# A change to a kernel

A Trainium2 kernel in Tile. Each change is traced through the code before it is run; then its result is given, and at the end why.

## The inputs

From the reference program:

~~~python
D_MODEL = 1024
BATCH = 1
SEQ = 1024
DEPTH = 1
DEC_BATCH = 1
DEC_SEQ = 512
PAST_LEN = 128
M_HEADS = 4
M_HEAD_DIM = 256
M_WIDTH = M_HEADS * M_HEAD_DIM
M_CHUNK = 128
M_CONV = 3
A_PATTERNS = ((128, 1), (512, 4), (2048, 16))
N_GROUPS = 3
A_HEADS = 8
A_HEAD_DIM = 64
A_WIDTH = A_HEADS * A_HEAD_DIM
A_QBLOCK = 64
N_BUCKETS = 32
MAX_DISTANCE = 1024
EPS = 1e-6
N_BRANCHES = 2
IN_SPLITS = (2 * M_WIDTH, M_WIDTH, M_WIDTH, M_WIDTH, 2 * M_HEADS, 2 * M_HEADS,
             3 * N_GROUPS * A_WIDTH, A_WIDTH, N_BRANCHES * D_MODEL)
IN_COLS = sum(IN_SPLITS)
kernel_name = "hybrid_mlstm_dilated_attn_encoder"
_drawn_inputs = setup_inputs
def setup_inputs(seed: int = 0) -> dict:
    key = jax.random.key(seed)
    ks = jax.random.split(key, 14)
    f32 = jnp.float32
    nrm = lambda k_, shape: jax.random.normal(k_, shape, f32)
    return {
        "x_prompt": nrm(ks[0], (BATCH, SEQ, D_MODEL)),
        "x_sample": nrm(ks[1], (DEC_BATCH, DEC_SEQ, D_MODEL)),
        "pre_norm_w": 1.0 + 0.1 * nrm(ks[2], (DEPTH, D_MODEL)),
        "w_in": nrm(ks[3], (DEPTH, D_MODEL, IN_COLS)) * D_MODEL ** -0.5,
        "m_conv_w": nrm(ks[4], (DEPTH, M_CONV, 2 * M_WIDTH)) * M_CONV ** -0.5,
        "m_conv_b": 0.01 * nrm(ks[5], (DEPTH, 2 * M_WIDTH)),
        "m_igate_b": 0.1 * nrm(ks[6], (DEPTH, 2, M_HEADS)),
        "m_fgate_b": jnp.linspace(3.0, 6.0, M_HEADS, dtype=f32)[None, None, :] + 0.1 * nrm(ks[7], (DEPTH, 2, M_HEADS)),
        "m_head_norm_w": 1.0 + 0.1 * nrm(ks[8], (DEPTH, M_HEADS, M_HEAD_DIM)),
        "w_proj_m": nrm(ks[9], (DEPTH, M_WIDTH, D_MODEL)) * M_WIDTH ** -0.5,
        "w_proj_a": nrm(ks[10], (DEPTH, A_WIDTH, D_MODEL)) * A_WIDTH ** -0.5,
        "w_out": nrm(ks[11], (DEPTH, D_MODEL, D_MODEL)) * D_MODEL ** -0.5,
        "post_norm_w": 1.0 + 0.1 * nrm(ks[12], (DEPTH, D_MODEL)),
        "rel_bias_table": 0.5 * nrm(ks[13], (N_BUCKETS, N_GROUPS, A_HEADS)),
    }
def setup_inputs(seed=0):
    import zlib
    import numpy as np
    out = dict(_drawn_inputs(seed))
    spreads = {}
    factors = {'m_conv_b': 8.0, 'm_igate_b': 42.989}
    for name, (base, spread) in spreads.items():
        noise = np.random.default_rng([zlib.crc32(name.encode()), seed]).standard_normal(out[name].shape)
        drawn = base * np.exp(spread * noise) if base else spread * noise
        out[name] = __import__('jax').numpy.asarray(drawn.astype(out[name].dtype))
    for name, factor in factors.items():
        out[name] = (out[name] * factor).astype(out[name].dtype)
    return out
~~~

## The kernel

This version passes the check below. Parts that the changes do not touch are left out, as marked.

~~~python
import itertools
import math
from contextlib import ExitStack
import numpy as np
import concourse.bass as bass
import concourse.tile as tile
from concourse import mybir
from concourse.masks import make_identity
import concourse._compat as _compat
def _quiet(msg, *args, **kwargs):
    kwargs.pop("level", None)
_compat.warn_once_per_call_stack = _quiet
_compat.log.warn_once_per_call_stack = _quiet
bass.log.warn_once_per_call_stack = _quiet
F32 = mybir.dt.float32
F32R = mybir.dt.float32r
AF = mybir.ActivationFunctionType
OP = mybir.AluOpType
DRAM = bass.MemoryType.DRAM
PSUM = bass.MemoryType.PSUM
P = 128
D = 1024
KT = D // P
BLK = 512
# ... lines 25 to 31 stand in the diff
EL = 512
LOG1P = [1.0 / ((2 * k + 1) * 4 ** k) for k in range(1, 9)]
OW = 132
VS, NV = 430, 2580
RING = 1024
VW = 322
U_MQ, U_MK, U_MV, U_MO, U_MZ = 0, 8, 16, 24, 32
U_AQ, U_AK, U_AV = 40, 52, 64
U_AZ, U_GA, U_GB = 76, 80, 88
B11, T2, B21, T3, T1, T4, B22 = range(7)
def _buckets(rel):
    nb = NB // 2
    exact = nb // 2
    n = np.abs(rel)
# ... lines 46 to 48 left out
def _one_hot():
    m = np.zeros((len(CASES), NB, EL), np.float32)
    off = np.arange(EL) - 255
    for i, (g, step) in enumerate(CASES):
# ... lines 53 to 55 left out
class Tokens:
    def __init__(self, dram, S, x, y, name):
        self.S, self.x, self.y, self.n, self.nblk, self.name = S, x, y, S // P, S // BLK, name
        t = lambda shape, what, dt=F32: dram.tile(shape, dt, name=f"{what}_{name}")
        self.qk = t([16, P, S], "qk")
        self.vs = t([2, S, D], "vs")
        self.G = t([8, P, S], "G")
        self.aqk = t([2, 24, P, S], "aqk")
        self.av = t([S, 1536], "av")
# ... lines 65 to 68 left out
        self.og = t([S, 3, 4, OW], "og")
class Rot:
    def __init__(self, net, bufs):
        self.net, self.at = net, 0
        self.bufs = [{F32R: b, F32: b.bitcast(F32)} for b in bufs]
        for i, b in enumerate(self.bufs):
            for x in b.values():
                net.owner[id(x)] = (self, i)
    def __call__(self, dt=F32):
        i = self.at % len(self.bufs)
        self.at += 1
        self.net.flush(lambda p: p[3] == (self, i))
        return self.bufs[i][dt]
# ... lines 82 to 84 left out
class Fill:
# ... lines 86 to 91 left out
    def load(self):
        more = 2
        while (len(self.ready) < min(self.base + len(self.net.wsplit), self.taken + self.ahead, len(self.srcs))
               and (more or len(self.ready) < self.taken)):
            if any(self.net.wsplit[0][0] is x for x in self.net.retired):
# ... lines 97 to 116 left out
    def stage(self, steps, shares):
# ... lines 118 to 135 left out
class Net:
# ... lines 137 to 141 left out
        self.defer, self.mixed, self.rows = False, set(), {}
        self.queued, self.pace = [], 1
        self.side = self.nc.sync
        self.lows = None
        self.scans, self.state, self.held, self.sum = [], [], [], None
        self.low_part = None
        self.retired = []
        self.narrow, self.acc, self.direct = {}, [None, None], {}
    def pool(self, stack, name, bufs, side, space=None):
# ... lines 151 to 161 left out
    def put(self, key, out, src, of, queue=None, lag=None):
        if self.defer:
            self.pending.append((self.clock + (lag or self.lag), key, (out, src), self.owner.get(id(of))))
        else:
            (queue or self.nc.sync).dma_start(out, src)
    def flush(self, which):
        now = [p for p in self.pending if which(p)]
        self.pending = [p for p in self.pending if not which(p)]
        for _, _, x, _ in now:
            self.nc.sync.dma_start(*x)
# ... lines 172 to 178 left out
    def queue(self, group, *load):
        self.queued.append((group, load))
# ... lines 181 to 185 left out
    def fetch(self, key, out, src, queue=None):
        self.flush(lambda p: p[1] == key)
        return (queue or self.nc.sync).dma_start(out, src)
    def take(self, name, dt=F32R, cols=2048):
        width = 2064 if name == "V0b" else 2112 if name[0] == "V" else 2048
        return self.arena.tile([P, width], F32R, name=name, bufs=1)[:, :cols].bitcast(dt)
# ... lines 192 to 222 left out
        nc.scalar.activation(junk, xt, AF.Square, accum_out=r[:, 0:1])
# ... lines 224 to 244 left out
    def constants(self, pool):
        nc, a = self.nc, self.a
        self.ident = pool.tile([P, P], F32, name="ident")
# ... lines 248 to 257 left out
    def bias_tables(self, sb, ps, dram):
# ... lines 259 to 273 left out
        self.erow = dram.tile([8 * m, EL], F32, name="erow")
# ... lines 275 to 278 left out
    def combos(self, ps, H, xt, r, junk, pw, plus, minus, again, diag):
        nc = self.nc
        part = lambda i, j: [x[:, j * BLK:(j + 1) * BLK] for x in xt[i]]
        a0, b0, a1, b1 = part(0, 0), part(0, 1), part(1, 0), part(1, 1)
# ... lines 283 to 296 left out
        def norm(i, t, j):
            if i and j and t % 2 == 0:
                two = r[4 + t // 2].rearrange("p (a b) -> p a b", a=3)
# ... lines 300 to 313 left out
        def put(m, k):
            if m == T4 and k == 0:
                again()
            p = banks.pop((B21, k)) if m == B22 else ps.tile([P, BLK], F32, name="d")
            banks[m, k] = p
            begun = m in turned
            for t in range(4) if begun else ():
                nc.tensor.matmul(p[:, t * P:(t + 1) * P], turned[m][t][:, k * P:(k + 1) * P], self.ident, is_transpose=True,
                                 start=t == 0, stop=True, skip_group_check=True)
            for of, one in others.get(m, ()):
                for x in range(2):
                    nc.tensor.matmul(p, one, H[x][of][:, k], start=not begun, stop=True, skip_group_check=True)
                    begun = True
            hi, lo = H[0][m][:, k], H[1][m][:, k]
            nc.scalar.activation(hi, p, AF.Copy)
            if m not in (B21, B22):
                self.low = nc.vector.tensor_sub(lo, p, hi.bitcast(F32))
                return None
            def rest():
                nc.tensor.matmul(p, minus, hi, start=False, stop=True, skip_group_check=True)
                nc.scalar.activation(lo, p, AF.Copy)
            return rest
# ... lines 336 to 343 left out
    def value_group(self, g, T, H, sb, us, co, ps, late=None, begin=None, u3=None, more=None, turn=None):
# ... lines 345 to 348 left out
        def split(x, at=None, parts=1):
# ... lines 350 to 368 left out
        def product(m, w, turns=(), outer=False, onto=None):
# ... lines 370 to 373 left out
            for i in range(4):
                for j in range(4):
                    t, k = (j, i) if outer else (i, j)
                    ts = slice(t * P, (t + 1) * P)
# ... lines 378 to 381 left out
        def out(t, blk, jc, c):
            r = slice(blk * BLK + t * P, blk * BLK + (t + 1) * P)
            c0 = 2 * VW * g + VW * jc
# ... lines 385 to 402 left out
        add = nc.vector.tensor_add
        if g == 0:
# ... lines 405 to 471 left out
            held = []
# ... lines 473 to 555 left out
    def pair_weights(self, ua, ub, sb):
# ... lines 557 to 559 left out
        for u in (ua, ub):
# ... lines 561 to 563 left out
            ws.append(w)
        at = [sb.tile([P, 2, 2, BLK], F32R, name="phla", bufs=2) for _ in range(2)]
        a1 = self.pair_split(ws[0], at[0])
# ... lines 567 to 569 left out
        s12 = self.pair_split(s, at[1])
        self.nc.gpsimd.tensor_sub(ws[1][:, 0], ws[0][:, 0], ws[1][:, 0])
        return (*ws, a1, s12, s, bs, us), last
    def unit_pair(self, weights, H, sb, cp, ps):
# ... lines 574 to 586 left out
        nc.scalar.activation(u2, m1, AF.Copy)
# ... lines 588 to 602 left out
    def conv_unit(self, u, T, raw, w, edges=True):
        nc, S = self.nc, T.S
# ... lines 605 to 608 left out
        nc.scalar.activation(y, raw[:, 0:S], AF.Identity, scale=cw[:, 0:1], bias=cw[:, 3:4])
        for i in (1, 2):
            nc.vector.scalar_tensor_tensor(y, raw[:, i:i + S], cw[:, i:i + 1], y, op0=OP.mult, op1=OP.add)
        nc.scalar.activation(th, y, AF.Tanh, scale=1.0 if u < U_MK else 16.0)
        nc.vector.scalar_tensor_tensor(y, th, 1.0, y, op0=OP.add, op1=OP.mult)
        self.put(("qk", T.S, u), T.qk[u], y, y)
    def silu(self, c, g, w):
        nc = self.nc
        th = w()
        nc.scalar.activation(th, c, AF.Tanh, scale=0.5)
        if g is None:
            g = th
            nc.vector.scalar_tensor_tensor(g, th, 1.0, c, op0=OP.add, op1=OP.mult)
        else:
            nc.vector.scalar_tensor_tensor(g, th, 1.0, g, op0=OP.add, op1=OP.mult)
        return g
    def gated(self, T, i, g):
        nc = self.nc
        nc.scalar.activation(g, g, AF.Copy, scale=self.hnw[:, i:i + 1])
        self.put(("G", T.S, i), T.G[i], g, g, nc.scalar)
# ... lines 629 to 634 stand in the diff
            parts = [(hi[:, :S - 64], lo[:, :S - 64], c[:, 64:]), (hi[:, S - 64:], lo[:, S - 64:], c[:, :64])]
        elif not keys and S // dil > P:
            by = lambda z: z.rearrange("p (r i) -> p r i", r=dil)
            x, n = c.rearrange("p (i r) -> p r i", r=dil), S // dil - 64
            parts = [(by(hi)[:, :, :n], by(lo)[:, :, :n], x[:, :, 64:]), (by(hi)[:, :, n:], by(lo)[:, :, n:], x[:, :, :64])]
        else:
            by = lambda z: z.rearrange("p (r i) -> p r i", r=dil)
            parts = [(by(hi), by(lo), c.rearrange("p (i r) -> p r i", r=dil))]
        for h, _, x in parts:
            nc.scalar.activation(h, x, AF.Copy, scale=1.0 if keys else 0.125)
        for h, l, x in parts:
            nc.vector.scalar_tensor_tensor(l, x, 1.0 if keys else 0.125, h.bitcast(F32), op0=OP.mult, op1=OP.subtract)
        self.put(("aqk", T.S, j), T.aqk[0, j], hi.bitcast(F32), hi)
        self.put(("aqk", T.S, j), T.aqk[1, j], lo.bitcast(F32), lo)
    def short_input(self, ps, xt):
        nc = self.nc
        nc.vector.memset(ps.tile([P, BLK], F32, name="d")[0:1, 0:1], 0.0)
        self.hT = [[self.take(f"H{2 * q + i}").rearrange("p (k t) -> p k t", k=4) for i in range(2)] for q in range(2)]
# ... lines 653 to 658 left out
    def unit(self, u, use):
        def make(weights):
            w = weights()
            ps = self.dense()
            for k in range(KT):
                c = slice(k * P, (k + 1) * P)
# ... lines 665 to 670 left out
    def value_units(self, T):
        nc = self.nc
        groups = NV // VS
        def put(t, lo, hi, ps):
            ts = slice(t * P, (t + 1) * P)
            if lo == 0:
                nc.scalar.activation(self.gates_of(T, t), ps[:, 0:16].rearrange("p (j h) -> p j h", h=4), AF.Copy)
            a0, a1 = max(lo, 16), min(hi, 16 + D)
            if a0 < a1:
                parts, x = [self.sw(F32R) for _ in range(2)], ps[:, a0 - lo:a1 - lo]
                h, l = (z[:, :a1 - a0] for z in parts)
                self.held = self.held[-3:] + [nc.scalar.activation(h, x, AF.Copy)]
                nc.vector.tensor_sub(l, x, h.bitcast(F32))
                for i, z in enumerate((h, l)):
                    self.put(("vs", T.S), T.vs[i, ts, a0 - 16:a1 - 16], z.bitcast(F32), parts[i], lag=1)
            a0 = max(lo, 16 + D)
            if a0 < hi:
                z = self.sw()
                self.held = self.held[-3:] + [nc.scalar.activation(z[:, :hi - a0], ps[:, a0 - lo:hi - lo], AF.Copy)]
                self.put(("av", T.S), T.av[ts, a0 - 16 - D:hi - 16 - D], z[:, :hi - a0], z, lag=1)
        def make(weights):
            fill = weights.__self__
            w, p = {}, {}
            for slot in range(8 * groups + 2):
                if slot == 1:
                    x = [self.take(x) for x in ("X0", "X1")]
# ... lines 697 to 699 left out
                for i in (slot // 2 - 1, slot // 2):
# ... lines 701 to 708 left out
                    wk, ts = w[g, kp], slice(t * P, (t + 1) * P)
# ... lines 710 to 721 left out
    def short_units(self, T):
# ... lines 723 to 743 left out
        def att(j):
# ... lines 745 to 764 left out
        T.gall = pool.tile([P, P], F32, name=f"gall{T.S}")
        self.nc.gpsimd.memset(T.gall, 0.0)
    def gate_tile(self, T, pool):
        T.col = pool.tile([P, 3, 64], F32, name=f"col{T.S}")
        T.gb = pool.tile([P, 1], F32, name=f"gb{T.S}")
        self.nc.sync.dma_start(T.gb, self.a[f"gb{T.n}"])
    def lanes(self, T, sb, bank, apart=False):
# ... lines 772 to 782 left out
        nc.scalar.activation(e, e, AF.Exp, scale=-1.0)
# ... lines 784 to 802 left out
        nc.vector.tensor_tensor_scan(cm, zero, u, NEG, op0=OP.add, op1=OP.max)
# ... lines 804 to 856 left out
        nc, S, n, b = self.nc, T.S, T.n, h % 2
# ... lines 858 to 877 left out
    def mlstm(self, T, fill, steps, first, banks, lead, after, beside=()):
        nc = self.nc
        S, n = T.S, T.n
# ... lines 881 to 883 left out
        self.lag = 2 if n > 4 else 3
        with ExitStack() as stack:
            sb = self.pool(stack, "ml" + T.name, 2, "right")
            ps = self.ml_ps = self.pool(stack, "ml_ps" + T.name, 2, "right", PSUM)
            bank = {"a": lambda: ps.tile([P, 4, P], F32, name="a"), "num": lambda: ps.tile([P, 512], F32, name="num"),
# ... lines 889 to 891 left out
            st = [sb.tile([P, n, P], F32, name=f"st{i}", bufs=1) for i in range(2)]
# ... lines 893 to 918 left out
            def rows(m, d):
                h, j = divmod(m, n // 2)
                if h < 4:
                    c0 = 2 * j if d == 0 else n - 2 - 2 * j
# ... lines 923 to 960 left out
            def core(k):
# ... lines 962 to 1015 left out
                nc.gpsimd.tensor_scalar(r[:, 1:2], r[:, 0:1], 16.0 / 256, 16 * EPS, op0=OP.mult, op1=OP.add)
                self.pooled = nc.gpsimd.tensor_tensor(r[:, 3:4], r[:, 1:2], self.mhalf[:, :1], op=OP.pow)
                nc.scalar.activation(hn, hs, AF.Copy, scale=r[:, 3:4])
                def turn():
                    self.need(("G", h))
                    ph = psum("a")
                    ym = self.ym_of()
                    for ct in range(2):
                        nc.tensor.transpose(ph[:, ct], hn[:, ct * P:(ct + 1) * P], self.ident)
                    y = ym.rearrange("p (c s) -> p c s", c=2)
                    nc.vector.tensor_mul(y, ph[:, :2], G[:, :, cs])
                    self.put(("ym", S, h), T.ym[2 * h:2 * h + 2, :, cs].rearrange("c p s -> p c s"), y, ym, lag=1)
                turns[k] = turn
            def load_G(h):
                for c in range(2):
                    self.queue(("G", h), ("G", S, 2 * h + c), G[:, c], T.G[2 * h + c])
            self.need(("qk", 0))
            for d in range(2):
                rows(0, d)
# ... lines 1035 to 1041 left out
            for k, (h, i, d) in enumerate(rounds):
# ... lines 1043 to 1052 left out
                if coming is not None and next(coming, coming) is coming:
                    coming = None
                if k % 4 < 2:
                    rows(k // 4 + 1, k % 4)
# ... lines 1057 to 1067 left out
                    next(beside, None)
            self.scans = []
            self.rest()
            for k in sorted(turns):
                self.tick()
                fill(1)
                turns[k]()
                for _ in range(2):
                    next(beside, None)
            self.close()
    def att_load(self, T, u):
        nc = self.nc
        g, pr = divmod(u, 4)
        S, n, dil = T.S, T.n, min(DILS[g], T.n)
# ... lines 1082 to 1087 stand in the diff
            q, v = half(self.qs, u), half(self.avs, u // 2)
            keys = lambda: [x for z in [self.take(f"V{u % 2}a")] for x in (z[:, :2 * S], z[:, 2 * S:])]
        else:
            if pr % 2 == 0:
                self.avs = self.take(f"K{u // 2 % 2}", F32)
            q, v = self.take(f"Q{u % 2}"), self.avs
            keys = lambda: [self.take(f"V{u % 2}{x}") for x in "ab"]
        q = q.rearrange("p (a s) -> p a s", a=2)
        v = v.rearrange("p (n c) -> p n c", c=256)
        qd, kd = T.aqk[:, u], T.aqk[:, u + 12]
        if wide:
            kk = self.narrow.get((T, "wide", u % 2)) or [x.rearrange("p (h s) -> p h s", h=2) for x in keys()]
            for hh, rows in enumerate((A, B)):
                self.queue(("att", u), ("aqk", S, u), q[rows, hh].bitcast(F32), qd[0, rows])
                self.queue(("att", u), ("aqk", S, u), q[(B, A)[hh], hh].bitcast(F32), qd[1, rows])
                other = (B, A)[hh]
                for i, to in ((0, A), (0, B), (1, rows)):
                    self.queue(("att", u), ("aqk", S, u + 12), kk[i][to, hh].bitcast(F32), kd[i, rows])
                if (T, "wide", u % 2) not in self.narrow:
                    self.zeros.append(lambda x=kk[1][other, hh]: nc.gpsimd.memset(x.bitcast(F32), 0.0))
            self.narrow[T, "wide", u % 2] = kk
            k = [x[:, hh] for x in kk for hh in range(2)]
        else:
            new = (T, u % 2) not in self.narrow
            if new:
                self.narrow[T, u % 2] = [x.rearrange("p (n b s) -> p n b s", n=n, b=2) for x in keys()]
            k = self.narrow[T, u % 2]
            self.queue(("att", u), ("aqk", S, u), q.bitcast(F32), qd.rearrange("a p s -> p a s"))
            for side, rows in enumerate((A, B)):
                for i in range(2):
                    if new:
                        nc.gpsimd.memset(k[i][rows, :, 1 - side].bitcast(F32), 0.0)
                    self.queue(("att", u), ("aqk", S, u + 12), k[i][rows, :, side].bitcast(F32), kd[i, rows].rearrange("p (n s) -> p n s", s=P))
        if pr % 2 == 0:
            c0 = 512 * g + 256 * (pr // 2)
            x = S // dil // P
            for r in range(dil):
# ... lines 1125 to 1133 stand in the diff
        W = 256 if wide else P
        q, k, v = qkv
        c0 = 128 * (pr % 2)
        def table(c):
            b = bias()[:, :2 * W].rearrange("p (h w) -> p h w", h=2)
            j = 8 * CASES.index((g, dil)) + 2 * pr
            for hh in range(2):
                e = self.erow[j + hh]
                self.queue(("table", u), None, b[:, hh],
                           bass.AP(tensor=e.tensor, offset=e.offset + 257 - c - W, ap=[[1, P], [1, W]]))
            return b[:, :, ::-1]
        by_four = n > 4
        og = T.og[:, g, pr]
        tiles, H = [], 64
        early, late = slice(H, P), slice(0, H)
        b0 = table(-H if wide else 0)
        if g == 0:
            for a in range(n - 1):
                tiles.append((P * a, P * a, (a, a + 1), b0, [(0, P, H + P * a, 1)], False))
            tiles.append((S - P, 0, (0, n - 1), b0, [(0, H, S - H, 1), (H, H, 0, 1)], True))
        elif wide:
            for r in range(dil):
                tiles.append((r * L, r * L, (2 * r, 2 * r + 1), b0, [(0, P, r + dil * H, dil)], False))
                tiles.append((r * L + P, r * L, (2 * r, 2 * r + 1), b0, [(0, H, r + dil * (L - H), dil), (H, H, r, dil)], True))
        else:
            for t in range(n):
                tiles.append((t * P, t * P, (t,), b0, [(0, P, t, dil)], False))
        def stages(turned, slot, batch, qp, kp, kt, bt, dst, ends):
            nk = 1 if ends else len(kt)
            W = nk * P
            pair = slice(kt[0], kt[-1] + 1, max(kt[-1] - kt[0], 1))
            qs = slice(qp, qp + P)
            ts = {}
            def products():
                lg = self.bank("lg")
                if wide:
                    ts["lg"] = [lg[:, 0], lg[:, 1]]
                    for hh in range(2):
                        for z in (k[hh], k[2 + hh]):
                            nc.tensor.matmul(lg[:, hh], q[hh][:, qs], z.rearrange("p (n j) -> p n j", j=P)[:, pair],
                                             start=z is k[hh], stop=z is not k[hh])
                else:
                    kk = [z[:, kt[0]].rearrange("p a j -> p (a j)") for z in k]
                    ts["lg"] = [lg[:, 0, :P], lg[:, 0, P:2 * P]]
                    self.mm3(lg[:, 0], (q[0][:, qs], q[1][:, qs]), kk, True, True)
            def softmax():
                ls = ts["ls"] = sb.tile([P, 2, 256], F32, name="ls", bufs=3)[:, :, :W]
                if not by_four:
                    ot = ts["ot"] = self.ot()
                else:
                    if slot == 0:
                        batch["of"] = self.ot()
                    ot = batch["of"].rearrange("p (t w) -> p t w", w=OW)[:, slot]
                nm = sb.tile([P, 2], F32, name="nm", bufs=3)
                blocks = [(late, slice(P, 2 * P), slice(0, P)), (early, slice(0, P), slice(P, 2 * P))]
                for hh in range(2):
                    for rows, of, by in blocks if ends else [(slice(0, P), slice(0, W), slice(0, W))]:
                        nc.vector.tensor_tensor_reduce(out=ls[rows, hh], in0=ts["lg"][hh][rows, of], in1=bt[rows, hh, by], scale=1.0,
                                                       scalar=NEG, op0=OP.add, op1=OP.max, accum_out=ot[rows, 130 + hh:131 + hh])
                nc.vector.tensor_scalar(nm, ot[:, 130:132], -1.0, None, op0=OP.mult)
                for hh in range(2):
                    self.held = self.held[-3:] + [nc.scalar.activation(ls[:, hh], ls[:, hh], AF.Exp, bias=nm[:, hh:hh + 1],
                                                                      accum_out=ot[:, 128 + hh:129 + hh])]
            def turn():
                pp = self.bank("pt")
                for hh in range(2):
                    for x in range(nk):
                        nc.tensor.transpose(pp[:, hh * nk + x], ts["ls"][:, hh, x * P:(x + 1) * P], self.ident)
                pt = ts["pt"] = sb.tile([P, 4, P], F32, name="pts", bufs=5 if by_four else 2)[:, :2 * nk]
                batch[slot] = (pt, kt, ends, dst)
                if turned:
                    last = nc.scalar.activation(pt, pp[:, :2 * nk], AF.Copy)
                else:
                    last = nc.vector.tensor_copy(pt, pp[:, :2 * nk])
                self.held = self.held[-3:] + [last]
            def output():
                pt, ot = ts["pt"], ts["ot"]
                po = self.bank("o").rearrange("p a b -> p (a b)")
                vh = lambda x, hh: v[:, x, c0 + hh * 64:c0 + hh * 64 + 64]
                if ends:
                    for hh in range(2):
                        nc.tensor.matmul(po[:, hh * P:hh * P + P], pt[:, hh], vh(pair, hh), start=True, stop=True)
                    by = po[:, :2 * P].rearrange("p (h x e) -> p h x e", h=2, x=2)
                    for x, rows in enumerate((early, late)):
                        last = nc.scalar.activation(ot[rows, :128].rearrange("p (h e) -> p h e", h=2), by[rows, :, x], AF.Copy)
                else:
                    for hh in range(2):
                        for x in range(nk):
                            nc.tensor.matmul(po[:, hh * 64:hh * 64 + 64], pt[:, hh * nk + x], vh(kt[x], hh), start=x == 0,
                                             stop=x == nk - 1)
                    last = nc.scalar.activation(ot[:, :128], po[:, :128], AF.Copy)
                self.held = self.held[-3:] + [last]
                for p0, cnt, row, stp in dst:
                    self.put(("og", S), og[row:row + (cnt - 1) * stp + 1:stp], ot[p0:p0 + cnt], ot)
            def columns():
                if slot < 3:
                    return
                po = self.bank("o").rearrange("p a b -> p (a b)")
                vh = lambda x, hh: v[:, x, c0 + hh * 64:c0 + hh * 64 + 64]
                for t in range(4):
                    pt, kt, ends, _ = batch[t]
                    of = lambda hh, a, b: po[hh * 64:hh * 64 + 64, t * P + a:t * P + b]
                    for x in range(len(kt)):
                        for hh in range(2):
                            if ends:
                                a, b = ((H, P), (0, H))[x]
                                nc.tensor.matmul(of(hh, a, b), vh(kt[x], hh), pt[:, hh, a:b], start=True, stop=True)
                            else:
                                nc.tensor.matmul(of(hh, 0, P), vh(kt[x], hh), pt[:, hh * len(kt) + x], start=x == 0,
                                                 stop=x == len(kt) - 1)
                oT = batch["oT"] = sb.tile([P, BLK], F32, name="oT", bufs=2)
                self.held = self.held[-3:] + [nc.scalar.activation(oT, po, AF.Copy)]
            def back():
                if slot < 3:
                    return
                pb = self.bank("pt")
                for t in range(4):
                    nc.tensor.transpose(pb[:, t], batch["oT"][:, t * P:(t + 1) * P], self.ident)
                of = batch["of"]
                ot = of.rearrange("p (t w) -> p t w", w=OW)
                self.held = self.held[-3:] + [nc.scalar.activation(ot[:, :, :P], pb, AF.Copy)]
                b = batch["at"]
                if g == 0:
                    m = 4 if b < n - 4 else 3
                    to = [(og[H + P * b:H + P * (b + m)].rearrange("(a p) w -> p a w", p=P), ot[:, :m])]
                    if m == 3:
                        to += [(og[S - H:], ot[late, 3]), (og[:H], ot[early, 3])]
                elif wide:
                    by = og.rearrange("(i r) w -> i r w", r=dil)[:, b // 2:b // 2 + 2]
                    to = [(by[H:L - H], ot[:, 0::2]), (by[L - H:], ot[late, 1::2]), (by[:H], ot[early, 1::2])]
                else:
# ... lines 1265 to 1273 stand in the diff
        nc = self.nc
        self.lag = 3
        with ExitStack() as st:
            ps = self.pool(st, "at_ps" + T.name, 2, "right", PSUM)
            with self.tc.issue_after(self.pooled.ins):
                while self.zeros:
                    self.pooled = self.zeros.pop()()
            if T.n > 4:
                tables = self.pool(st, "bias" + T.name, 1, "right")
                bias = Rot(self, [tables.tile([P, BLK], F32, name=f"bias{i}", bufs=1) for i in range(4)])
                sb = self.pool(st, "at" + T.name, 2, "right")
                for name, shape, bufs in (("ls", [P, 2, 256], 3), ("pts", [P, 4, P], 5), ("oT", [P, BLK], 2)):
                    sb.tile(shape, F32, name=name, bufs=bufs)
                raw = sb.tile([P, RING], F32, name="wraw2", bufs=1)
                self.wraw.insert(0, raw)
# ... lines 1289 to 1295 stand in the diff
            shape = {"lg": [P, 2, 256], "pt": [P, 4, P], "o": [P, 4, P]}
            make = lambda b: ps.tile(shape[b], F32, name=b, bufs=2)
            spare = {b: make(b) for b in banks}
            self.bank = lambda b: spare.pop(b) if b in spare else make(b)
            tiles = []
            fill.stage(steps, 12 * T.n)
            self.xo_end = fill.done + steps
            def ready(u):
                nonlocal bias
                if u == 4 and T.n <= 4:
                    b = [x[F32] for x in bias.bufs]
                    bias = Rot(self, [b[i][:, c:c + 256].bitcast(F32R) for i in range(2) for c in (0, 256)])
                    self.xo_bufs.insert(0, ("stage", b[2:]))
                at = len(self.queued)
                qkv = first if u == 0 else self.att_load(T, u)
                mid = len(self.queued)
                made = self.attention(T, u, qkv, bias, sb, ps)
                if T.n > 4:
                    self.queued[at:] = self.queued[mid:] + self.queued[at:mid]
                return made
            coming = ready(0)
            self.need(("table", 0))
            for i in range(12):
                now = coming
                for j, t in enumerate(now):
                    if j == 1:
# ... lines 1322 to 1324 left out
                        elif after:
# ... lines 1326 to 1332 left out
                    if j == 0:
                        self.need(("att", i))
                    if j == 1:
                        self.need(("table", i))
                    tiles.append(t)
                    self.att_round(tiles, fill)
                    if len(tiles) in at:
                        next(beside, None)
            for _ in range(4 if T.n > 4 else 3):
                self.tick()
                tiles.append(None)
                self.att_round(tiles, fill)
            self.close()
            self.held = []
            if T.n > 4:
                self.wraw = [x for x in self.wraw if x is not raw]
                self.deep = 1
# ... lines 1350 to 1359 stand in the diff
        cs = [self.take(x, F32)[:, :12 * OW].rearrange("p (g a w) -> p g a w", g=3, a=4) for x in cs]
        ys = [self.take(x, F32) for x in ys]
        az_of = Rot(self, azs + [y[:, 1536:2048] for y in ys])
        az_of.at = -(T.n - 1) % len(az_of.bufs)
        def load(t):
            self.fetch(("og", T.S), cs[t % 2], T.og[t * P:(t + 1) * P])
        by = lambda x: x.rearrange("p g (a b) -> p g a b", a=4)
        def weigh(t):
            c = cs[t % 2]
            w = sb.tile([P, 4, 8], F32, name="cw8", bufs=2)
            den, mx = c[:, :, :, 128:130], c[:, :, :, 130:132]
            top = by(w[:, 3:4])[:, 0]
            nc.vector.tensor_tensor(top, mx[:, 0], mx[:, 1], op=OP.max)
            nc.vector.tensor_tensor(top, top, mx[:, 2], op=OP.max)
            nc.vector.tensor_sub(by(w[:, :3]), mx, top[:, None].to_broadcast([P, 3, 4, 2]))
            nc.scalar.activation(w[:, :3], w[:, :3], AF.Exp)
            wd = sb.tile([P, 3, 8], F32, name="wd8", bufs=2)
            nc.vector.tensor_tensor(by(wd), by(w[:, :3]), den, op=OP.mult)
# ... lines 1378 to 1380 left out
            nc.vector.scalar_tensor_tensor(w[:, :3], w[:, :3], 0.5, wd[:, 1][:, None, :].to_broadcast([P, 3, 8]), op0=OP.mult,
                                           op1=OP.mult)
            return w[:, :3]
        def mix(t, g):
            c = cs[t % 2]
            y = ys[t % 2][:, :1536].rearrange("p (g a w) -> p g a w", g=3, a=4)
            nc.vector.tensor_tensor(y[:, g].rearrange("p a (b e) -> p a b e", e=64),
                                    c[:, g, :, :128].rearrange("p a (b e) -> p a b e", e=64),
                                    by(w[t])[:, g][:, :, :, None].to_broadcast([P, 4, 2, 64]), op=OP.mult)
        def add(t, g):
            y = ys[t % 2][:, :1536].rearrange("p (g x) -> p g x", g=3)
            nc.vector.tensor_add(y[:, 0], y[:, 0], y[:, g])
        def turn(t, az):
            p = bank()
            for ct in range(4):
                nc.tensor.transpose(p[:, ct], ys[t % 2][:, ct * P:(ct + 1) * P], self.ident)
            ya = az.rearrange("p (c s) -> p c s", c=4)
            nc.vector.tensor_mul(ya, p, ya)
            if T in self.direct and t == T.n - 1:
                hi, lo = (x[:, :, t * P:(t + 1) * P] for x in self.direct[T])
                nc.scalar.activation(hi, ya, AF.Copy)
                nc.vector.tensor_sub(lo, ya, hi.bitcast(F32))
                return
            self.put(("ym", T.S, 4), T.ym[8:12, :, t * P:(t + 1) * P].rearrange("c p s -> p c s"), ya, az, lag=2 if slow else None)
# ... lines 1405 to 1407 left out
        for t in range(T.n):
# ... lines 1409 to 1412 left out
            steps = [lambda: w.append(weigh(t))] + [(lambda g=g: mix(t, g)) for g in range(3)]
            steps += [(lambda g=g: add(t, g)) for g in (1, 2)] + [lambda: t and turn(t - 1, az[t - 1])]
            for i, step in enumerate(steps):
                with ExitStack() as st:
                    if i < 6:
                        for x in (*self.splits, *((self.sum, *self.state) if slow else ())):
                            if x is not None:
                                st.enter_context(self.tc.issue_after(x.ins))
                    step()
                if i == 6 and t == T.n - 1 and T in self.direct:
                    self.mixed.add(T)
# ... lines 1424 to 1479 left out
                g = gates[br, ct] = self.osb.tile([P, BLK], F32, name="gab", bufs=3)
# ... lines 1481 to 1520 left out
        for i, (which, bufs) in enumerate(self.xo_bufs):
# ... lines 1522 to 1527 left out
    def final(self, T, b):
        nc, a = self.nc, self.a
        m = self.rows[T, b] = []
        def make(weights):
# ... lines 1532 to 1561 left out
            for slot in range(2 * 8 + 2):
                for i in (slot // 2 - 1, slot // 2):
# ... lines 1564 to 1572 left out
                    c, ts = slice(u * BLK, (u + 1) * BLK), slice(t * P, (t + 1) * P)
# ... lines 1574 to 1590 left out
def body(tc, a):
# ... lines 1592 to 1594 left out
    with ExitStack() as st:
        st.enter_context(tc.manual_schedule(engines={mybir.EngineType.PE}))
        pool = lambda name, bufs, **kw: st.enter_context(tc.tile_pool(name=name, bufs=bufs, side="left", **kw))
        N.const = pool("const", 1)
        N.dram = dram = st.enter_context(tc.tile_pool(name="dram", bufs=1, space=DRAM))
        A = Tokens(dram, 1024, a[x1], a[y1], "a")
# ... lines 1601 to 1605 left out
        with ExitStack() as s1:
            hp = N.pool(s1, "H", 1, "left")
            place = lambda x, m: hp.tile([P, 4, BLK], F32R, name=f"H{x}{m}")
            H = [[place(x, m) for m in range(7)] for x in "hl"]
            s2, late = ExitStack(), []
            with ExitStack() as sv:
# ... lines 1612 to 1623 left out
                rows = lambda i, t: nc.sync.dma_start(xt[i][t], A.x[i * BLK + t * P:i * BLK + (t + 1) * P])
# ... lines 1625 to 1658 left out
                more, turn = N.pool(sv, "more", 1, "left"), itertools.cycle(range(5))
# ... lines 1660 to 1676 left out
            with ExitStack() as s4:
# ... lines 1678 to 1721 left out
                for j in range(4):
# ... lines 1723 to 1726 left out
                    for t in (2 * j, 2 * j + 1) if j < 2 else ():
                        xt.append(xs.tile([P, D], F32, name=f"xs{t}"))
# ... lines 1729 to 1864 left out
~~~

## The check

Each version is built for the chip and then run in the instruction-level simulator with its race detector on. The run must end, and the outputs must be finite and agree with the reference within bounds. A version can fail by a data race, a semaphore race, a deadlock, NaN or inf, wrong values, a read of memory that it has not written, or a refusal by the build. The simulator fills memory that was never written with NaN and refuses most reads of bytes that still belong to an earlier tile. Tile gives a tile its slot at its first write; tiles of one tag take their slots in the order in which the code first writes them, while other ready work may be reordered; a deadlock over slots is found when the kernel is built.

## Change 1, to the kernel above

~~~diff
--- before.py
+++ after.py
@@ -25,7 +25,7 @@
 NB = 32
 MAXD = 1024
 HALF = 64
-CASES = ((0, 1), (1, 4), (2, 8), (2, 4))
+CASES = ((0, 1), (1, 4), (2, 16), (2, 8))
 EPS = 1e-6
 NEG = -1e30
 DILS = (1, 4, 16)
@@ -629,6 +629,12 @@
     def att_unit(self, j, c, T, w):
         nc, S = self.nc, T.S
         keys, g = j >= 12, j % 12 // 4
+        if g == 2:
+            x = w()
+            nc.scalar.activation(x.rearrange("p (r i) -> p r i", i=64), c.rearrange("p (i r) -> p r i", i=64), AF.Copy,
+                                 scale=1.0 if keys else 0.125)
+            self.put(("aqk", T.S, j), T.aqk[0, j], x, x)
+            return
         dil = min(DILS[g], S // P)
         hi, lo = w(F32R), w(F32R)
         if g == 0 and not keys:
@@ -1082,6 +1088,8 @@
         wide = S // dil > P
         A, B = slice(0, 64), slice(64, P)
         half = lambda x, i: x[:, i % 2 * 2 * S:(i % 2 + 1) * 2 * S]
+        if g == 2:
+            return self.compact_load(T, u)
         if S == BLK:
             if u == 0:
                 self.qs, self.avs = self.take("Q0"), self.take("X1", F32)
@@ -1125,9 +1133,97 @@
                 self.queue(("att", u), ("av", S), v[:, r * x:(r + 1) * x],
                            T.av[:, c0:c0 + 256].rearrange("(x p r) c -> r p x c", p=P, r=dil)[r])
         return [q[:, 0], q[:, 1]], k, v
+    def compact_load(self, T, u):
+        nc, S, pr = self.nc, T.S, u % 4
+        q = self.qs[:, u % 2 * 2 * S:][:, :S].bitcast(F32) if S == BLK else self.take(f"Q{u % 2}", F32)[:, :S]
+        new = (T, "compact", u % 2) not in self.narrow
+        if new:
+            x = [self.take(f"V{u % 2}{x}", F32) for x in ("a" if S == BLK else "ab")]
+            self.narrow[T, "compact", u % 2] = [z[:, i * 2 * S:(i + 1) * 2 * S].rearrange("p (h s) -> p h s", h=2)
+                                                for i, z in ((0, x[0]), (S == BLK, x[-1]))]
+        k, v = self.narrow[T, "compact", u % 2]
+        if new:
+            self.queued += self.values_of(T, u, v)
+        self.queue(("att", u), ("aqk", S, u), q, T.aqk[0, u])
+        for hh in range(2):
+            rows = slice(64 * hh, 64 * hh + 64)
+            for z in (k, v) if new else ():
+                nc.gpsimd.memset(z[rows, 1 - hh], 0.0)
+            self.queue(("att", u), ("aqk", S, u + 12), k[rows, hh], T.aqk[0, u + 12, rows])
+        return q, k, v
+    def values_of(self, T, u, v):
+        loads = []
+        for hh in range(2):
+            c0 = D + P * (u % 4) + 64 * hh
+            loads.append((("att", u), (("av", T.S), v[64 * hh:64 * hh + 64, hh].rearrange("p (r e) -> p r e", e=64),
+                                       T.av[:, c0:c0 + 64].rearrange("(i r) e -> i r e", i=64))))
+        return loads
+    def compact(self, T, u, qkv, bias, sb):
+        nc, n = self.nc, T.n
+        q, k, v = qkv
+        og = T.og[:, 2, u % 4].rearrange("(i t b) w -> b i t w", t=n, b=2)
+        bt = bias()[:, :P].rearrange("p (h w) -> p h w", h=2)
+        halves = [slice(64 * b, 64 * b + 64) for b in range(2)]
+        for hh in range(2):
+            e = self.erow[8 * (2 if n > 4 else 3) + 2 * (u % 4) + hh]
+            for x in halves:
+                self.queue(("table", u), None, bt[x, hh], bass.AP(tensor=e.tensor, offset=e.offset + 193, ap=[[1, 64], [1, 64]]))
+        bt = bt[:, :, ::-1]
+        def batch(b0):
+            ts = {}
+            of = lambda t, b: 64 * (2 * (b0 + t) + b)
+            def products():
+                lg = ts["lg"] = self.bank("lg").rearrange("p a b -> p (a b)")
+                for t in range(4):
+                    for b, x in enumerate(halves):
+                        c = slice(of(t, b), of(t, b) + 64)
+                        nc.tensor.matmul(lg[x, t * P:(t + 1) * P], q[:, c], k[:, :, c], start=True, stop=True)
+            def softmax(i):
+                if i == 0:
+                    ts["st"] = sb.tile([P, 4, 4], F32, name="st", bufs=2)
+                    ts["ls"] = sb.tile([P, 2, 256], F32, name="ls", bufs=3).rearrange("p a b -> p (a b)").rearrange(
+                        "p (t h w) -> p t h w", t=4, h=2)
+                lg = ts["lg"].rearrange("p (t h w) -> p t h w", t=4, h=2)[:, i]
+                ls, st = ts["ls"][:, i], ts["st"][:, i]
+                nm = sb.tile([P, 2], F32, name="nm", bufs=3)
+                for hh in range(2):
+                    nc.vector.tensor_tensor_reduce(out=ls[:, hh], in0=lg[:, hh], in1=bt[:, hh], scale=1.0, scalar=NEG, op0=OP.add,
+                                                   op1=OP.max, accum_out=st[:, 2 + hh:3 + hh])
+                nc.vector.tensor_scalar(nm, st[:, 2:4], -1.0, None, op0=OP.mult)
+                for hh in range(2):
+                    self.held = self.held[-3:] + [nc.scalar.activation(ls[:, hh], ls[:, hh], AF.Exp, bias=nm[:, hh:hh + 1],
+                                                                      accum_out=st[:, hh:hh + 1])]
+            def turn(i):
+                pp = self.bank("pt")
+                if i == 0:
+                    ts["pt"] = sb.tile([P, 4, P], F32, name="pts", bufs=5 if n > 4 else 2)
+                for j in range(2):
+                    nc.tensor.transpose(pp[:, j], ts["ls"][:, 2 * i + j].rearrange("p h w -> p (h w)"), self.ident)
+                pt = ts["pt"][:, 2 * i:2 * i + 2]
+                self.held = self.held[-3:] + [nc.scalar.activation(pt, pp[:, :2], AF.Copy) if i else nc.vector.tensor_copy(pt, pp[:, :2])]
+            def output():
+                po = self.bank("o")
+                for t in range(4):
+                    for b, x in enumerate(halves):
+                        c = of(t, b)
+                        nc.tensor.matmul(po[x, t], ts["pt"][:, t, x], v[:, :, c:c + 64], start=True, stop=True)
+                if b0 == n - 4 and u < 10:
+                    self.queued[:0] = self.values_of(T, u + 2, v)
+                put = self.ot_batch()
+                ot = put.rearrange("p (t w) -> p t w", w=OW)
+                nc.gpsimd.tensor_copy(ot[:, :, P:], ts["st"])
+                self.held = self.held[-3:] + [nc.scalar.activation(ot[:, :, :P], po, AF.Copy)]
+                for b, x in enumerate(halves):
+                    self.put(("og", T.S), og[b, :, b0:b0 + 4], ot[x], put, lag=1)
+            on = lambda f, *x: (lambda: f(*x))
+            return [{6: on(turn, 0)}, {6: on(turn, 1)}, {5: products, 1: on(softmax, 1), 2: on(softmax, 3)},
+                    {0: on(softmax, 0), 1: on(softmax, 2), 3: output}]
+        return [x for b0 in range(0, n, 4) for x in batch(b0)]
     def attention(self, T, u, qkv, bias, sb, ps):
         nc = self.nc
         g, pr = divmod(u, 4)
+        if g == 2:
+            return self.compact(T, u, qkv, bias, sb)
         S, n, dil = T.S, T.n, min(DILS[g], T.n)
         L = S // dil
         wide = L > P
@@ -1265,9 +1361,7 @@
                     to = [(og.rearrange("(p t) w -> p t w", t=dil)[:, b:b + 4], ot)]
                 for x in to:
                     self.put(("og", S), *x, of)
-            if by_four:
-                return products, softmax, turn, columns, back
-            return products, softmax, turn, output
+            return dict(enumerate((products, softmax, turn, columns, back) if by_four else (products, softmax, turn, output)))
         batches = [{"at": 4 * i} for i in range(n // 4)]
         return [stages(i % 2, i % 4, batches[i // 4], *x) for i, x in enumerate(tiles)]
     def attend(self, T, fill, steps, first, banks, outs, after=None, beside=None, at=()):
@@ -1289,7 +1383,17 @@
                 self.deep = 2
             else:
                 sb = self.pool(st, "at" + T.name, 2, "right")
-            self.ot = Rot(self, [sb.tile([P, (4 if T.n > 4 else 1) * OW], F32, name=f"ot{i}", bufs=1) for i in range(outs)])
+            if T.n > 4:
+                self.ot = Rot(self, [sb.tile([P, 4 * OW], F32, name=f"ot{i}", bufs=1) for i in range(outs)])
+                self.ot_batch = self.ot
+            else:
+                o = sb.tile([P, outs * OW], F32, name="ot", bufs=1)
+                self.ot = Rot(self, [o[:, i * OW:(i + 1) * OW] for i in range(outs)])
+                four = Rot(self, [o[:, :4 * OW]])
+                def ot_batch():
+                    self.flush(lambda p: p[3] is not None and p[3][0] is self.ot)
+                    return four()
+                self.ot_batch = ot_batch
             if T.n <= 4:
                 tables = self.pool(st, "bias" + T.name, 1, "right")
                 bias = Rot(self, [tables.tile([P, BLK], F32, name=f"bias{i}", bufs=1) for i in range(4)])
@@ -1350,10 +1454,10 @@
             if T.n <= 4:
                 self.xo_bufs = [x for x in self.xo_bufs if x[0] != "stage"]
     def att_round(self, tiles, fill):
-        for age, stage in ((0, 0), (1, 1), (2, 2), (4, 4), (None, None), (3, 3)):
+        for age, stage in ((0, 0), (1, 1), (2, 2), (4, 4), (None, None), (3, 3), (0, 5), (4, 6)):
             if age is None:
                 fill(1)
-            elif age < len(tiles) and tiles[-1 - age] is not None and stage < len(tiles[-1 - age]):
+            elif age < len(tiles) and tiles[-1 - age] is not None and stage in tiles[-1 - age]:
                 tiles[-1 - age][stage]()
     def combine(self, T, bank, cs, ys, sb, azs, slow):
         nc = self.nc
~~~

### Trace

1. The hunks, in diff order.
 - `CASES`: the two group-2 rows become (2,16) and (2,8). The count stays 4.
 - `att_unit`: group 2 stores one fp32 copy in `T.aqk[0, j]`, residue-major in runs of 64.
 - `att_load`: group 2 goes to `compact_load`.
 - New `compact_load`, `values_of` and `compact`: these touch arena tags Q, V0a/V0b, V1a/V1b; pool tags `st` (new), `ls`, `nm`, `pts`; PSUM tags `lg`, `pt`, `o`.
 - `attention`: dispatch to `compact`, and stages returned as a dict.
 - `attend`: for `T.n <= 4` one tile `ot` of `outs*OW` columns, with `ot_batch`.
 - `att_round`: adds (0,5) and (4,6), and tests `stage in`.

2. Table indices. Old non-wide load: offset 257-0-128 = 129, reversed over 128, so `bt[p,w] = e[129+p+127-w] = e[256+p-w]`. New load: offset 193, reversed over 64, so `e[193+p+63-w] = e[256+p-w]`. The centre is the same. Both halves load the same square, since p counts from 0 in each. Row `8*(2 if n > 4 else 3)`: n=8 takes (2,16), n=4 takes (2,8). With S=1024 a run of 64 has step 1024/64 = 16; with S=512 the step is 8. They match. Groups 0 and 1 still find (0,1) and (1,4). The mask lines of `_one_hot` are left out; (2,8) was already a case finer than the dilation of 16, so the mixed residues at S=512 were already a kind of row it had to build.

3. Layout in `att_unit`. `x` as "p (r i)" with i=64 and `c` as "p (i r)" with i=64 both give [P, S/64, 64]. The old last branch reshaped whole `hi` against whole `c`, so width S is established. Does any reader still want `T.aqk[1, j]` for group 2? `compact_load` reads only `aqk[0]`, and the other reader, lines after `if g == 2: return`, is never reached. That closes.

4. `compact_load`. S=1024: k is the first 2048 columns of V*a, v of V*b. S=512: `(S == BLK, x[-1])` gives i=True, so v is columns 1024:2048 of V*a. k: rows 0:64 hold head 0 in `[.,0]`, rows 64:128 head 1 in `[.,1]`; the memset covers `z[rows, 1-hh]`, the complement. All four quarters are written. v has the same form by `values_of`: c0 = 1024 + 128·pr + 64·hh, at most 1472, ending at 1536, inside `av`. Source row = i·(S/64)+r, agreeing with step 3.

5. Slot reuse of V. Can the memset of a new V0a meet a live reader? Assuming `ready(i+1)` is called at j == 1 (the call lies in left-out lines, after the printed `if j == 1:`), V0a's last old user is u=6, whose products run at age 0 within its own unit, before `ready(8)` in unit 7. Likewise u=7 against `ready(9)`. The old tile's loads were issued by `need(("att", 6))`. The release has no accessor still to be traced.

6. Refilling v. For u=8 and 9 `new` is true and values are queued. For u=10 and 11 nothing in `compact_load` queues them; `if b0 == n - 4 and u < 10: self.queued[:0] = self.values_of(T, u + 2, v)` does, right after u's last output matmuls, so the overwrite is traced after its readers. When? Output runs at age 3 from the fourth tile, at j=2 of unit u+1. `need(("att", u+2))` comes later, at j=0 of u+2, also for n=4 with four tiles per unit. k and q of u+2 may load earlier, but u's products run at its third-from-start slot in the last batch, within unit u. Every tile is filled before its use.

7. Rounds of one batch, tiles 0..3.
 - Round 2: (0,5) products.
 - Round 3: softmax(0) by (0,0), which creates `st` and `ls`; then softmax(1) by (1,1).
 - Round 4: softmax(2), softmax(3), then turn(0) by (4,6).
 - Round 5: turn(1).
 - Round 6: output by (3,3), then the next batch's products.
 Each producer is traced before its consumer. Last batch: turn(0), turn(1), output fall in trailing rounds 1, 2, 3; even n=4 has three trailing rounds. Per unit n tiles remain, so `12 * T.n` still holds.

8. Slots. `lg` per batch is held from round 2 to 4, two buffers. `pts` at n=4: u=7's last tile turns at m+2 and outputs at m+3; turn(0) of u=8 is at m+5. `ls` with three: old softmax m+1, old turn m+2, new softmax m+4. On n=8 the old `columns` is at m+3 and `back` at m+4, before the new turn. Each wait points to work traced earlier, so no cycle appears. `st` adds 128 bytes before padding.

9. Matmul forms. Products: lhsT `q[:, c]` is [128,64], rhs `k[:, :, c]` [128,2,64], output [64,128] at partitions 0 or 64. The zero quarters remove the other head. Eight matmuls with start=True share a bank; does a start destroy a neighbour? The Trainium skill says that first_mm clears bits over the bank and written quadrants, not data, and nothing accumulates between these matmuls. Both halves use all 128 rows, and the skill allows different column tiles to access one bank together. Output: `pt[:, t, x]` is [(h w), 64 queries], rhs `v[:, :, c:c+64]`, result (h e) in `po[x, t]`. The greatest c is 64·15 = 960 at S=1024, ending at 1024.

10. Engines. `tensor_tensor_reduce` takes one PSUM input (`lg`) and one SBUF input (`bt`), within the skill's one-PSUM-input limit for VectorE. `nc.gpsimd.tensor_copy(ot[:, :, P:], ts["st"])` touches SBUF alone, 4 columns, as OW-P = 4. Order in `st`: sums 0:2, maxima 2:4, landing in 128:130 and 130:132 as `weigh` reads. Masked scores stay finite, and the diagonal offset 0 is in every row, so each sum is positive.

11. Stores. "(i t b) w -> b i t w" puts residue 2t+b at token 2n·i+2t+b, the residue of `of(t, b)`. Each store is [64,4,132] on both sides, and 2·64·n rows cover S.

12. `ot` on the short sequence. Do pending stores from the narrow slices survive the wide buffer? `ot_batch` flushes every pending store whose owner is `self.ot` before `four()`, and `four()` flushes its own previous one; the views overlap in one tile, so Tile orders the later writes after those DMAs. `o[:, :4 * OW]` needs `outs >= 4`; the call giving `outs` is left out, so the printed lines show no violation.

13. Weighing. Shapes, indices, stage order and slot life all closed. The riskiest new access is the overwrite of the cached v for units 10 and 11, closed by `self.queued[:0] = self.values_of(T, u + 2, v)` standing after the output matmuls and before the `need`. What remains open is `outs` and the left-out mask and queue code. The forecast is that the version passes.

Verdict before the run: it passes the check (chance of passing: 77 in 100).

### Result

The version passed the check.

## Why change 1 passed

A near version deadlocked:

~~~text
DeadlockException: Deadlock detected!
Tile gab_20302 (needed by I-20303, InstDMACopy from kernel.py::188) is waiting for a slot of tag 'gab' (without tag= or offset=, a tile's tag is its name) of pool 'out' (bufs=3); all of that tag's slots are held by gab_20130, gab_20170, gab_20226.
Tile V0a_19965 (needed by I-19972, InstDMACopy from kernel.py::188) is waiting for a slot of tag 'V0a' (without tag= or offset=, a tile's tag is its name) of pool 'arena' (bufs=1); all of that tag's slots are held by V0a_19964.
[cut]
~~~

From that version to this one (the hunks that bear on the fault; 3 others are left out):

~~~diff
--- before.py
+++ after.py
@@ -1137,8 +1137,12 @@
         nc, S, pr = self.nc, T.S, u % 4
         q = self.qs[:, u % 2 * 2 * S:][:, :S].bitcast(F32) if S == BLK else self.take(f"Q{u % 2}", F32)[:, :S]
-        x = [self.take(f"V{u % 2}{x}", F32) for x in ("aa" if S == BLK else "ab")]
-        k, v = (z[:, i * 2 * S:(i + 1) * 2 * S].rearrange("p (h s) -> p h s", h=2) for i, z in zip((0, S == BLK), x))
         new = (T, "compact", u % 2) not in self.narrow
-        self.narrow[T, "compact", u % 2] = True
+        if new:
+            x = [self.take(f"V{u % 2}{x}", F32) for x in ("a" if S == BLK else "ab")]
+            self.narrow[T, "compact", u % 2] = [z[:, i * 2 * S:(i + 1) * 2 * S].rearrange("p (h s) -> p h s", h=2)
+                                                for i, z in ((0, x[0]), (S == BLK, x[-1]))]
+        k, v = self.narrow[T, "compact", u % 2]
+        if new:
+            self.queued += self.values_of(T, u, v)
         self.queue(("att", u), ("aqk", S, u), q, T.aqk[0, u])
         for hh in range(2):
@@ -1147,8 +1151,12 @@
                 nc.gpsimd.memset(z[rows, 1 - hh], 0.0)
             self.queue(("att", u), ("aqk", S, u + 12), k[rows, hh], T.aqk[0, u + 12, rows])
-            c0 = D + P * pr + 64 * hh
-            self.queue(("att", u), ("av", S), v[rows, hh].rearrange("p (r e) -> p r e", e=64),
-                       T.av[:, c0:c0 + 64].rearrange("(i r) e -> i r e", i=64))
         return q, k, v
+    def values_of(self, T, u, v):
+        loads = []
+        for hh in range(2):
+            c0 = D + P * (u % 4) + 64 * hh
+            loads.append((("att", u), (("av", T.S), v[64 * hh:64 * hh + 64, hh].rearrange("p (r e) -> p r e", e=64),
+                                       T.av[:, c0:c0 + 64].rearrange("(i r) e -> i r e", i=64))))
+        return loads
     def compact(self, T, u, qkv, bias, sb):
         nc, n = self.nc, T.n
@@ -1204,10 +1208,14 @@
                         c = of(t, b)
                         nc.tensor.matmul(po[x, t], ts["pt"][:, t, x], v[:, :, c:c + 64], start=True, stop=True)
-                ot = ts["of"].rearrange("p (t w) -> p t w", w=OW)
+                if b0 == n - 4 and u < 10:
+                    self.queued[:0] = self.values_of(T, u + 2, v)
+                put = self.ot_batch()
+                ot = put.rearrange("p (t w) -> p t w", w=OW)
+                nc.gpsimd.tensor_copy(ot[:, :, P:], ts["st"])
                 self.held = self.held[-3:] + [nc.scalar.activation(ot[:, :, :P], po, AF.Copy)]
                 for b, x in enumerate(halves):
-                    self.put(("og", T.S), og[b, :, b0:b0 + 4], ot[x], ts["of"], lag=1)
+                    self.put(("og", T.S), og[b, :, b0:b0 + 4], ot[x], put, lag=1)
             on = lambda f, *x: (lambda: f(*x))
-            return [{4: on(turn, 0)}, {4: on(turn, 1)}, {5: products, 1: on(softmax, 1), 2: on(softmax, 3)},
+            return [{6: on(turn, 0)}, {6: on(turn, 1)}, {5: products, 1: on(softmax, 1), 2: on(softmax, 3)},
                     {0: on(softmax, 0), 1: on(softmax, 2), 3: output}]
         return [x for b0 in range(0, n, 4) for x in batch(b0)]
~~~

The easiest place to break was the single slot of each V tag, since `take` asks for `bufs=1`. In the near version `self.take(f"V{u % 2}{x}", F32) for x in ("aa" if S == BLK else "ab")` took V0a twice on the short sequence: k in one tile, v in the other.

The message shows that pair: V0a_19965 waits for the slot and V0a_19964 holds it. Their adjacent numbers point to "aa"; with "ab" a unit takes V0a once. One unit's attention needs both tiles. The near loads queued k, then v, for each head, so the v load needing a slot likely stood before the second head's k load. The first tile could not be released without products that need that k. The message does not print the whole cycle; the waiting gab_20302 is likely a consequence.

The version now takes one V*a for the short sequence, `for i, z in ((0, x[0]), (S == BLK, x[-1]))` cuts k and v from it, and `self.narrow` keeps both. Units 10 and 11 take no new V tile. Their values arrive through `self.queued[:0] = self.values_of(T, u + 2, v)`, traced after the last output matmuls, so old readers come before the refill. That a tile gets its slot at its first write is the checker's stated rule.

On a chip. No chip run of this version is shown, and a pass in the simulator leaves that open.

The trace in hindsight. The forecast was right. Steps 4 to 6 decided it: k and v share one V*a at S=512, the first take follows its old readers, and the refill follows the outputs. The trace did not name the fault shown here, two live tiles on one `bufs=1` tag, though its reading of `x[-1]` rules it out. The pass settles the doubt over `outs` in step 12 and, in the simulator, the left-out mask and queue code. Step 2 rested on left-out `_one_hot` lines, step 5 assumed where `ready(i+1)` is called, and step 10's finite masked scores rest on unseen lines. Recounts agree: output at j=2 of the next unit, greatest c 960, `st` 128 bytes.

To carry over. When a change takes tiles by tag from a pool with `bufs=1`, count the takes of each tag that must be live together in every branch, and check whether a load behind the second take is needed to release the first.
